# A change to a kernel

A Trainium2 kernel in raw Bass. Each change is traced through the code before it is run; then its result is given, and at the end why.

## The inputs

From the reference program:

~~~python
D_MODEL = 1024
BATCH = 1
SEQ = 1024
DEPTH = 1
DEC_BATCH = 8
DEC_SEQ = 8
PAST_LEN = 4096
PAGE_SIZE = 128
MLA_HEADS = 8
NOPE_DIM = 64
ROPE_DIM = 32
V_DIM = 64
Q_LORA = 384
KV_LORA = 256
MLA_WIDTH = MLA_HEADS * V_DIM
MLA_SCALE = (NOPE_DIM + ROPE_DIM) ** -0.5
ROPE_THETA = 10000.0
Q_BLOCK = 128
CONV_DIM = D_MODEL // 2
CONV_WIDTH = 3
MEM_LEN = 256
X_HEADS = 4
X_HEAD_DIM = 128
X_WIDTH = X_HEADS * X_HEAD_DIM
X_SCALE = X_HEAD_DIM ** -0.5
N_BRANCH = 3
NORM_EPS = 1e-6
DEEPNORM_ALPHA = (2 * DEPTH) ** 0.25
DEEPNORM_BETA = (8 * DEPTH) ** -0.25
NEG_INF = -1e30
SPLIT_SIZES = (Q_LORA, KV_LORA, ROPE_DIM, MLA_WIDTH,
               CONV_DIM, CONV_DIM, CONV_DIM, CONV_DIM,
               X_WIDTH, X_WIDTH, N_BRANCH * D_MODEL)
IN_COLS = int(sum(SPLIT_SIZES))
SPLIT_POINTS = tuple(int(v) for v in np.cumsum(SPLIT_SIZES)[:-1])
kernel_name = "hybrid_mla_shortconv_memxattn_step"
~~~

The reference program's inputs, by name, type and shape:

~~~text
x_prompt: float32 [1, 1024, 1024]
x_sample: float32 [8, 8, 1024]
mem_prompt: float32 [1, 256, 1024]
cache_ckv: float32 [1, 320, 128, 256]
cache_kr: float32 [1, 320, 128, 32]
cache_conv: float32 [1, 8, 2, 512]
cache_mem_k: float32 [1, 8, 256, 4, 128]
cache_mem_v: float32 [1, 8, 256, 4, 128]
page_table: int32 [8, 32]
w_in: float32 [1, 1024, 7328]
q_norm_g: float32 [1, 384]
kv_norm_g: float32 [1, 256]
w_uq: float32 [1, 384, 768]
w_uk: float32 [1, 256, 8, 64]
w_uv: float32 [1, 256, 8, 64]
conv_w: float32 [1, 3, 512]
w_mk: float32 [1, 1024, 512]
w_mv: float32 [1, 1024, 512]
w_p_mla: float32 [1, 512, 1024]
w_p_conv: float32 [1, 512, 1024]
w_p_x: float32 [1, 512, 1024]
w_o: float32 [1, 1024, 1024]
ln_g: float32 [1, 1024]
ln_b: float32 [1, 1024]
~~~

## The kernel

This version passes the check below. Parts that the changes do not touch are left out, as marked.

~~~python
from contextlib import ExitStack
import numpy as np
import concourse.bass as bass
from concourse import mybir
F32 = mybir.dt.float32
F32R = mybir.dt.float32r
I32 = mybir.dt.int32
ALU = mybir.AluOpType
ACT = mybir.ActivationFunctionType
AX = mybir.AxisListType.X
P = 128
BANK = 512
TOP = 229344
D = 1024
KT = D // P
SEQ, DECB, DECS, MEM = 1024, 8, 8, 256
CONV_W = 3
NS = DECB * DECS
T = SEQ + NS
NPT = SEQ // P
NT = NPT + 1
PAST, PAGE = 4096, 128
NPAGES = PAST // PAGE
H, NOPE, ROPE, VD = 8, 64, 32, 64
QK = NOPE + ROPE
HALF = ROPE // 2
QL, KVL = 384, 256
QT, CT = QL // P, KVL // P
MLAW, CONVD, XH, XD = H * VD, D // 2, 4, 128
XW = XH * XD
LAT = QL + KVL + ROPE
# ... lines 32 to 41 left out
C_QX = C_ZC + CONVD
# ... lines 43 to 51 left out
class Map:
    def __init__(self, nc, at):
        self.nc, self.at = nc, at
    def __call__(self, name, shape, dt=F32):
        n = 4
        for s in shape[1:]:
            n *= s
        t = self.nc.alloc_sbuf_tensor_at(name, shape, dt, offset=self.at)
        self.at += (n + 31) // 32 * 32
        return t
def project_latents(nc, ps, a, k, at):
# ... lines 63 to 96 left out
    with ExitStack() as c:
        sem = lambda n: k["sem"]("p1_" + n)
# ... lines 99 to 112 left out
        def _(sp):
            sp.dma_start(k["ident"][:, :], a["ident"]).then_inc(consts, 16)
            def w_dma(u):
# ... lines 116 to 119 left out
                src = w_in[u % KT * P:(u % KT + 1) * P]
                src = src[:, 0:LAT] if u < KT else src[:, C_QX:C_QX + XW]
                sp.dma_start(wr[:, u % RAW, 0:width(u)], src).then_inc(w_got[u % RAW], 16)
            def x_dma(i):
                if i >= 2:
                    sp.wait_ge(turned, i - 1)
                src = a["x_prompt"][0, i * P:(i + 1) * P] if i < NPT else a["x_sample"].rearrange("b s d -> (b s) d")
                sp.dma_start(xs[0:rows(i), i % 2, :], src).then_inc(x_in[i % 2], 16)
# ... lines 128 to 144 left out
            sp.dma_start(gkv[:, :], a["kv_norm_g"].broadcast_to([P, KVL])).then_inc(got, 16)
# ... lines 146 to 206 left out
        def _(act):
            def x_hi(i):
                r = rows(i)
                act.wait_ge(turned, i + 1)
                src = ps[:, 2 * (i % 2):2 * (i % 2) + 2, :].rearrange("p b (j w) -> p (b j) w", w=P)
                nc.scalar.activation(xh[:, :, i * P:i * P + r], src[:, :, 0:r], ACT.Copy).then_inc(xh_done, 1)
            def w_hi(u):
                hi, _, t = halves(u)
                act.wait_ge(w_got[u % RAW], 16 * (u // RAW + 1))
                nc.scalar.activation(hi[:, t, :], wr[:, u % RAW, 0:width(u)], ACT.Copy).then_inc(wh_done, 1)
# ... lines 217 to 244 left out
            for j in range(2):
                nc.scalar.activation(kvh[:, j], k["ukv"][:, j], ACT.Copy).then_inc(kv_split, 1)
# ... lines 247 to 256 left out
        def _(dve):
            dve.memset(k["ssq"][NS:P, NT - 1, :], 1.0).then_inc(zeroed, 2)
# ... lines 259 to 262 left out
            def x_lo(i):
                r = rows(i)
                dve.wait_ge(xh_done, i + 1)
                src = ps[:, 2 * (i % 2):2 * (i % 2) + 2, :].rearrange("p b (j w) -> p (b j) w", w=P)
                tok = slice(i * P, i * P + r)
                dve.tensor_tensor(xl[:, :, tok], src[:, :, 0:r], f32(xh[:, :, tok]), ALU.subtract).then_inc(xl_done, 1)
# ... lines 269 to 317 left out
            dve.tensor_copy(k["cn"][:, :], tok[0:NS, NPT, QL:QL + KVL])
# ... lines 319 to 330 left out
def make_qkv(nc, ps, a, k, at):
# ... lines 332 to 337 left out
    with ExitStack() as c:
        sem = lambda n: k["sem"]("p2_" + n)
# ... lines 340 to 346 left out
        def _(sp):
            sp.dma_start(a["new_ckv_p"][0, 0].rearrange("(t p) c -> p t c", p=P),
                         tok[:, 0:NPT, QL:QL + KVL]).then_inc(out, 16)
            sp.dma_start(a["new_ckv_s"][0].rearrange("b s c -> (b s) c"),
                         tok[0:NS, NPT, QL:QL + KVL]).then_inc(out, 16)
            sp.dma_start(a["new_kr_p"][0, 0].rearrange("(t p) c -> p t c", p=P), kr[:, 0:NPT, :]).then_inc(out, 16)
            sp.dma_start(a["new_kr_s"][0].rearrange("b s c -> (b s) c"), kr[0:NS, NPT, :]).then_inc(out, 16)
# ... lines 354 to 397 left out
        def _(act):
# ... lines 399 to 412 left out
            def keep(i):
# ... lines 414 to 423 left out
                nc.scalar.activation(k["k"][:, i, :, 0:NOPE], ps[:, 6, :].rearrange("p (h n) -> p h n", n=NOPE),
                                     ACT.Copy).then_inc(k_kept, 1)
                act.wait_ge(v_done, i + 1)
                nc.scalar.activation(k["v"][:, i, :, :], ps[:, 7, :].rearrange("p (h n) -> p h n", n=VD),
                                     ACT.Copy).then_inc(v_kept, 1)
# ... lines 429 to 434 left out
        def _(dve):
# ... lines 436 to 447 left out
            def rope(i):
# ... lines 449 to 459 left out
                dve.tensor_tensor(qr, t1[0:r], t2[0:r], ALU.add).then_inc(q_rope, 1)
# ... lines 461 to 469 left out
def prompt_attention(nc, ps, a, k, at):
# ... lines 471 to 476 left out
    PR, PT, LAG = 8, 4, 3
    QB = 2 * P
    pr = m("p3_pr", [P, PR, SEQ])
    pt = m("p3_pt", [P, PT, BANK])
# ... lines 481 to 512 left out
    with ExitStack() as c:
        sem = lambda n: k["sem"]("p3_" + n)
        turned, hi_done, lo_done = sem("turned"), sem("hi_done"), sem("lo_done")
        pt_act, pt_dve = sem("pt_act"), sem("pt_dve")
        scored, maxed, exped, recd, normed = sem("scored"), sem("maxed"), sem("exped"), sem("recd"), sem("normed")
# ... lines 518 to 540 left out
        def _(pe):
            def turn(item):
# ... lines 543 to 546 left out
                for j in range(4):
                    i = (part % 2) * 4 + j
                    src = k["q"][:, i, n * QK:(n + 1) * QK] if part < 2 else k["k"][:, i, n, :]
                    last = pe.transpose(ps[0:QK, 4 + p % 2, j * P:(j + 1) * P], src, k["ident"][:, :])
                last.then_inc(turned, 1)
            def turn_probs(item):
                _, g, m = item
                p = place[item]
                wait_out(pe, ring[p - 2])
                if m == 0:
                    pe.wait_ge(normed, 2 * g + 2)
                for x, (kt, e) in enumerate(members(item)):
                    last = pe.transpose(ps[:, 4 + p % 2, x * P:(x + 1) * P],
                                        pr[:, (2 * g + e) % PR, kt * P:(kt + 1) * P], k["ident"][:, :])
                last.then_inc(turned, 1)
            def scores(n):
                h, i = units[n]
                s, b = h % 2, 2 * (n % 2)
                if n % NPT == 0:
                    pe.wait_ge(lo_done, 4 * h + 3)
                elif n % NPT == 2:
                    pe.wait_ge(lo_done, 4 * h + 4)
                if n >= 2:
                    pe.wait_ge(exped, n - 1)
                q = slice(i * P, (i + 1) * P)
                for ck in range(i // 4 + 1):
                    k0, kn = ck * BANK, min(BANK, (i + 1) * P - ck * BANK)
                    diag = ck == i // 4
                    for j, (x, w) in enumerate(((qh, kh), (qh, kl), (ql, kh))):
                        last = pe.matmul(ps[:, b + ck, 0:kn], x[:, s, q], w[:, s, k0:k0 + kn],
                                         start=(j == 0), stop=(j == 2 and not diag))
                    if diag:
                        last = pe.matmul(ps[:, b + ck, kn - P:kn], id_r[:, :], caus_r[:, :], start=False, stop=True)
                last.then_inc(scored, 1)
            def values(item):
                _, g, m = item
                h, j = blocks[g]
                c = chunk_no[item]
                wait_out(pe, item)
                if m == 0 and g >= 2:
                    pe.wait_ge(y_done, g - 1)
                on = dict(start=(m == 0), stop=(m == j))
                pe.matmul(ps[0:VD, 6 + g % 2, 0:QB], k["v"][:, 2 * m, h, :], pt[:, c % PT, 0:QB], **on)
                q0 = 0 if m < j else P
                last = pe.matmul(ps[VD:2 * VD, 6 + g % 2, q0:QB], k["v"][:, 2 * m + 1, h, :],
                                 pt[:, c % PT, QB:2 * QB - q0], **on)
                last.then_inc(valued, 1)
# ... lines 594 to 617 left out
        def _(act):
            def high(item):
                act.wait_ge(turned, place[item] + 1)
                if item[1] >= 2:
                    act.wait_ge(scored, (item[1] - 1) * NPT)
                src, hi, _ = turn_ends(item)
                nc.scalar.activation(hi, src, ACT.Copy).then_inc(hi_done, 1)
            def keep(item):
# ... lines 626 to 629 left out
                src, dst = chunk_ends(item)
                nc.scalar.activation(dst, src, ACT.Copy).then_inc(pt_act, 1)
            def exp(n):
# ... lines 633 to 637 left out
                src = ps[:, b:b + n_chunks(n), :].rearrange("p b w -> p (b w)")
                nc.scalar.activation(pr[:, n % PR, 0:w], src[:, 0:w], ACT.Exp, bias=nmax[:, n % PR:n % PR + 1],
                                     accum_out=tot[:, n % PR:n % PR + 1]).then_inc(exped, 1)
            def keep_low(g):
# ... lines 642 to 645 left out
                nc.scalar.activation(low[:, g % 2, q0:QB], ps[VD:2 * VD, 6 + g % 2, q0:QB], ACT.Copy).then_inc(low_done, 1)
# ... lines 647 to 663 left out
        def _(dve):
            def lower(item):
                dve.wait_ge(hi_done, turn_no[item] + 1)
                src, hi, lo = turn_ends(item)
                dve.tensor_tensor(lo, src, f32(hi), ALU.subtract).then_inc(lo_done, 1)
            def keep(item):
# ... lines 670 to 673 left out
                src, dst = chunk_ends(item)
                dve.tensor_copy(dst, src).then_inc(pt_dve, 1)
            def row_max(n):
                w, b = (units[n][1] + 1) * P, 2 * (n % 2)
                dve.wait_ge(scored, n + 1)
                if n >= PR:
                    dve.wait_ge(exped, n - PR + 1)
                src = ps[:, b:b + n_chunks(n), :].rearrange("p b w -> p (b w)")
                dve.tensor_reduce(nmax[:, n % PR:n % PR + 1], src[:, 0:w], AX, ALU.max, negate=True).then_inc(maxed, 1)
# ... lines 683 to 687 left out
            def join(g):
# ... lines 689 to 694 left out
                dve.tensor_tensor(out[:, q0:QB], ps[0:VD, 6 + g % 2, q0:QB], low[:, g % 2, q0:QB],
                                  ALU.add).then_inc(y_done, 1)
# ... lines 697 to 723 left out
G = NPAGES // 4
NG = DECB * G
LAG, NAT, RAWR, PRE = G + 2, G + 11, 8, 16
def decode_space(nc, k, at):
# ... lines 728 to 738 left out
    e["raw_in"] = [k["sem"](f"p5_raw_in{j}") for j in range(NAT)]
# ... lines 740 to 754 left out
def cross_prompt(nc, ps, a, k, at, e):
    m = Map(nc, at)
    MT = MEM // P
# ... lines 758 to 761 left out
    kT = m("p4_kT", [P, XH, MEM])
    pr, pt = m("p4_pr", [P, 2, MEM]), m("p4_pt", [P, 2, MT, P])
# ... lines 764 to 770 left out
    with ExitStack() as c:
        sem = lambda n: k["sem"]("p4_" + n)
# ... lines 773 to 777 left out
        k_turned, kt_done = sem("k_turned"), sem("kt_done")
        scored, maxed, exped, recd = sem("scored"), sem("maxed"), sem("exped"), sem("recd")
        p_turned, pt_done, o_done, y_done = sem("p_turned"), sem("pt_done"), sem("o_done"), sem("y_done")
# ... lines 781 to 783 left out
        def _(sp):
            sp.dma_start(e["pages"][:, :], a["page_table"].rearrange("(o b) n -> o (b n)", o=1)
                         .broadcast_to((P, DECB * NPAGES))).then_inc(pages_in, 16)
# ... lines 787 to 799 left out
        def _(pe):
# ... lines 801 to 836 left out
            pe.wait_ge(kt_done, 1)
            pe.wait_ge(kv_kept, 4)
            def values(n):
                i, h = units[n]
                pe.wait_ge(pt_done, n + 1)
                if n >= 2:
                    pe.wait_ge(y_done, n - 1)
                for j in range(MT):
                    last = pe.matmul(ps[:, 7 - 4 * (n % 2), 0:P], pt[:, n % 2, j, :],
                                     mkv[:, 1, j, h * P:(h + 1) * P], start=(j == 0), stop=(j == MT - 1))
                last.then_inc(o_done, 1)
            for n in range(NU + 2):
                if n < NU:
# ... lines 850 to 852 left out
                    pe.matmul(ps[:, 4 + n % 2, 0:MEM], k["qx"][:, h, i * P:(i + 1) * P], kT[:, h, :],
                              start=True, stop=True).then_inc(scored, 1)
                if 1 <= n <= NU:
                    pe.wait_ge(exped, n)
                    if n >= 3:
                        pe.wait_ge(pt_done, n - 2)
                    for j in range(MT):
                        last = pe.transpose(ps[:, 6 - 4 * ((n - 1) % 2), j * P:(j + 1) * P],
                                            pr[:, (n - 1) % 2, j * P:(j + 1) * P], k["ident"][:, :])
                    last.then_inc(p_turned, 1)
                if n >= 2:
                    values(n - 2)
            for i in range(NPT):
# ... lines 866 to 868 left out
                for t in range(XH):
                    last = pe.transpose(ps[:, i % 2, t * P:(t + 1) * P], y[:, i, t * P:(t + 1) * P], k["ident"][:, :])
                last.then_inc(y_turned, 1)
        @block.scalar
        def _(act):
            act.wait_ge(turned, 1)
            nc.scalar.activation(memT[:, :, :].rearrange("p t w -> p (t w)"), ps[:, 0:4, :].rearrange("p b w -> p (b w)"),
                                 ACT.Copy).then_inc(mt_done, 1)
            for n in range(NU + 1):
# ... lines 878 to 885 left out
                if n:
# ... lines 887 to 890 left out
                    nc.scalar.activation(pt[:, q, :, :].rearrange("p j w -> p (j w)"), ps[:, 6 - 4 * q, 0:MEM],
                                         ACT.Copy).then_inc(pt_done, 1)
            for i in range(NPT):
                act.wait_ge(y_turned, i + 1)
                nc.scalar.activation(k["y_x"][:, :, i * P:(i + 1) * P],
                                     ps[:, i % 2, :].rearrange("p (t w) -> p t w", w=P), ACT.Copy).then_inc(y_kept, 1)
        @block.vector
        def _(dve):
            dve.wait_ge(q_turned, 1)
            q = ps[:, 4, :].rearrange("p (h w) -> p h w", w=NS)
# ... lines 901 to 905 left out
            for z in range(2):
                for t in range(CT):
# ... lines 908 to 911 left out
            for j in range(4):
                part = slice(32 * j, 32 * (j + 1))
                last = dve.tensor_scalar(e["rows"][part, :], e["pages"][part, :].rearrange("p (n z) -> p n z", z=4)[:, :, j],
                                         32.0, e["row_in"][part, :], ALU.mult, ALU.add)
            last.then_inc(rows_done, 1)
            for kind in range(2):
                if kind:
                    dve.wait_ge(lat_done, 1)
                    for t in range(CT):
# ... lines 921 to 926 left out
            dve.tensor_copy(kT[:, :, :].rearrange("p h w -> p (h w)"),
                            ps[:, 4:6, :].rearrange("p b w -> p (b w)")).then_inc(kt_done, 1)
            for n in range(NU + 2):
                if n < NU:
                    dve.wait_ge(scored, n + 1)
# ... lines 932 to 955 left out
def load_mem(sp, a, kv, b, done):
    for j, name in enumerate(("cache_mem_k", "cache_mem_v")):
# ... lines 958 to 960 left out
def late_space(nc, k, e):
    late = {}
    m = Map(nc, k["kv_at"])
    late["kv"] = m("p6_kv_early", [P, KV_EARLY, 2, MEM // P, XW])
    assert m.at <= k["dec_at"]
    x_at = TOP - 8 * KT * T
    m = Map(nc, x_at)
    late["xh"], late["xl"] = m("p7_xh", [P, KT, T], F32R), m("p7_xl", [P, KT, T], F32R)
    def x_free(part, t):
        lo = x_at + 4 * T * (part * KT + t) - e["end"]
        slots = range(lo // (16 * KVL), min((lo + 4 * T - 1) // (16 * KVL), NAT - 1) + 1)
        return max(max(n for n in range(NG) if n % NAT == s) for s in slots) + 1
    late["x_free"] = x_free
    return late
# ... lines 975 to 986 stand in the diff
    ptn = m("p5_ptn", [NS, 2, R])
    qc, qr = m("p5_qc", [P, 2, CT, R]), m("p5_qr", [P, 2, 4, R])
    gmax, nmax, mh = m("p5_gmax", [P, 2, G + 2]), m("p5_nmax", [P, 2]), m("p5_mh", [P, 2])
    tots, tot, rec = m("p5_tots", [P, 2, G + 1]), m("p5_tot", [P, 2]), m("p5_rec", [R, 2])
# ... lines 991 to 996 stand in the diff
        turned, kt_done = sem("turned"), sem("kt_done")
        r_turned, rt_done = sem("r_turned"), sem("rt_done")
        q_ready, cleared = sem("q_ready"), sem("cleared")
        scored, s_done = sem("scored"), sem("s_done")
        upper, shifted, low_max, maxed, exped = (sem("upper"), sem("shifted"), sem("low_max"), sem("maxed"),
                                                 sem("exped"))
# ... lines 1003 to 1008 stand in the diff
        @block.sync
        def _(sp):
            regs = [sp.alloc_register(f"page{j}") for j in range(4)]
            for n in range(PRE, NG):
                if n >= NAT:
                    sp.wait_ge(pv_done, n - NAT + 1)
                load_pages(sp, a, e, regs, n)
                b = n - (NG - 2 * G)
                if 0 <= b < KV_EARLY:
                    load_mem(sp, a, late["kv"][:, b], b, k["kv_early"][b])
            for part, t in X_EARLY:
                sp.wait_ge(pv_done, late["x_free"](part, t))
                load_x(sp, k, late, part, t)
        @block.tensor
        def _(pe):
            def turn(n):
                s = n % NAT
                pe.wait_ge(raw_in[s], 64 * (n // NAT + 1))
                for t in range(CT):
                    u = CT * n + t
                    if u >= 3:
                        pe.wait_ge(kt_done, u - 2)
                    for j in range(4):
                        last = pe.transpose(ps[:, u % 3, j * P:(j + 1) * P], raw_c[:, s, j, t * P:(t + 1) * P],
                                            k["ident"][:, :])
                    last.then_inc(turned, 1)
            def turn_side(n):
                p = n - LAG
                if n in side_of:
                    pe.wait_ge(rt_done, side_of[n])
                for x in (n + 2, n + 3):
                    if x < NG:
                        pe.wait_ge(raw_r_in[x % RAWR], 16 * (x // RAWR + 1))
                        last = pe.transpose(ps[:, 3, x % 2 * P:(x % 2 + 1) * P], raw_r[:, x % RAWR, :], k["ident"][:, :])
# ... lines 1043 to 1054 stand in the diff
                bank = 4 + it % 2
                pe.wait_ge(q_ready, b + 1)
                if it >= 2:
                    pe.wait_ge(s_done, it - 1)
                for t in range(CT):
                    u = CT * n + t
                    pe.wait_ge(kt_done, u + 1)
                    for e in range(2):
                        pe.matmul(ps[e * R:(e + 1) * R, bank, 0:HK], qc[:, q, t, :], kT[:, u % 8, e * HK:(e + 1) * HK],
                                  start=(t == 0), stop=False)
                pe.wait_ge(rt_done, n // 2 + 1)
                for f in range(2):
                    for e in range(2):
                        last = pe.matmul(ps[e * R:(e + 1) * R, bank, f * P:(f + 1) * P], qr[:, q, 2 * e + f, :],
                                         rT[:, n % 4, :], start=False, stop=(f == 1))
                last.then_inc(scored, 1)
                if g == G - 1:
                    it += 1
                    pe.wait_ge(s_done, it - 1)
                    o = ps[0:R, 4 + it % 2, 0:NS]
                    for t in range(CT):
                        pe.matmul(o, qc[:, q, t, :], k["cnT"][:, t, :], start=(t == 0), stop=False)
# ... lines 1077 to 1123 stand in the diff
        def _(act):
            def copies(n):
                for t in range(CT):
                    u = CT * n + t
                    act.wait_ge(turned, u + 1)
                    if n >= 4:
                        act.wait_ge(scored, item((n - 4) // G, (n - 4) % G) + 1)
                    nc.scalar.activation(kT[:, u % 8, :], ps[:, u % 3, :], ACT.Copy).then_inc(kt_done, 1)
            def exps(b, g):
                act.wait_ge(maxed, b + 1)
                if g == -1 and b >= 2:
                    act.wait_ge(tot_done, b - 1)
                r = R if g < 0 else P
                x = sn[:, b % 2, :] if g < 0 else sc[:, (b * G + g) % NAT, :]
                nc.scalar.activation(x, x, ACT.Exp, bias=nmax[0:r, b % 2:b % 2 + 1],
                                     accum_out=tots[0:r, b % 2, g + 1:g + 2]).then_inc(exped, 1)
            copies(0)
            copies(1)
            for n in STEPS:
                b, g = n // G, n % G
# ... lines 1144 to 1161 stand in the diff
                s = b % 2
                if b >= 2:
                    dve.wait_ge(scored, item(b - 2, G) + 1)
                tok = slice(b * DECS, (b + 1) * DECS)
                for t in range(CT):
                    dve.tensor_copy(qc[:, s, t, :].rearrange("p (h w) -> p h w", w=DECS), qlat[:, t, :, tok])
                for j in range(4):
                    part = slice(j * ROPE, (j + 1) * ROPE)
                    last = dve.tensor_copy(qr[part, s, j, :].rearrange("p (h w) -> p h w", w=DECS), qrope[part, :, tok])
                last.then_inc(q_ready, 1)
            def side(n):
                p = n - LAG
                dve.wait_ge(r_turned, side_of.get(n, 0) + 1)
                if n + 2 < NG:
                    if n >= 2:
                        dve.wait_ge(scored, item((n - 1) // G, (n - 1) % G) + 1)
                    x = (n + 2) % 4
# ... lines 1179 to 1190 stand in the diff
                dve.wait_ge(scored, it + 1)
                if n >= NAT:
                    dve.wait_ge(p_turned, (n - NAT) // 2 + 1)
                if g == 0 and b >= 2:
                    dve.wait_ge(maxed, b - 1)
                dve.tensor_tensor_reduce(sc[:, n % NAT, :], ps[:, 4 + it % 2, 0:HK], zero[:, :], 1.0, -3e38,
                                         ALU.add, ALU.max, gmax[:, b % 2, g:g + 1]).then_inc(s_done, 1)
                if g == G - 1:
                    it += 1
# ... lines 1200 to 1203 left out
                    dve.tensor_reduce(mh[R:P, s:s + 1], gmax[R:P, s, 0:G], AX, ALU.max).then_inc(upper, 1)
                    dve.wait_ge(scored, it + 1)
                    if b >= 2:
                        dve.wait_ge(p_turned, (b - 2) * G // 2 + 1)
                    dve.tensor_tensor_reduce(sn[:, s, :], ps[0:R, 4 + it % 2, 0:NS], mask[:, b, :], 1.0, -3e38,
                                             ALU.add, ALU.max, gmax[0:R, s, G:G + 1]).then_inc(s_done, 1)
                    dve.wait_ge(upper, b + 1)
                    if b >= 2:
                        dve.wait_ge(low_max, b - 1)
                    dve.tensor_copy(gmax[0:R, s, G + 1:G + 2], mh[R:P, s:s + 1]).then_inc(shifted, 1)
                    dve.wait_ge(shifted, b + 1)
                    dve.wait_ge(s_done, it + 1)
                    if b >= 2:
                        dve.wait_ge(exped, (b - 1) * (G + 1))
                    dve.tensor_reduce(nmax[0:R, s:s + 1], gmax[0:R, s, :], AX, ALU.max, negate=True).then_inc(low_max, 1)
# ... lines 1219 to 1228 stand in the diff
                if b >= 2:
                    dve.wait_ge(tot_shift, b - 1)
                    dve.wait_ge(o_normed, b - 1)
                dve.tensor_reduce(tot[:, s:s + 1], tots[:, s, :], AX, ALU.add).then_inc(tot_done, 1)
                dve.wait_ge(tot_done, b + 1)
                dve.tensor_copy(tlow[:, s:s + 1], tot[R:P, s:s + 1]).then_inc(tot_shift, 1)
                dve.wait_ge(tot_shift, b + 1)
                dve.tensor_tensor(tsum[:, s:s + 1], tot[0:R, s:s + 1], tlow[:, s:s + 1], ALU.add).then_inc(tot_sum, 1)
                dve.wait_ge(tot_sum, b + 1)
# ... lines 1238 to 1246 stand in the diff
            dve.memset(zero[:, :], 0.0)
            dve.memset(qr[:, :, :, :], 0.0)
            dve.memset(tots[:, :, :], 0.0).then_inc(cleared, 1)
# ... lines 1250 to 1261 stand in the diff
                for x in (n, n + 1):
                    if x < NG:
# ... lines 1264 to 1273 stand in the diff
        def _(pool):
            for n in range(RAWR, NG):
                pool.wait_ge(r_turned, (n - RAWR) // 2 + 1)
                gather_rotary(nc, a, e, n)
def merge_jobs():
    jobs = []
    for br, z0 in ((1, C_ZC), (2, C_ZX), (0, C_ZM)):
        for j in range(4):
            if br == 1:
# ... lines 1283 to 1289 left out
def merge_units(jobs):
    return [(j, u) for j, job in enumerate(jobs) for u in range(1 if job[0] == "proj" else 2)]
def merge_space(nc, k, at, late):
    e = {}
    m = Map(nc, at)
# ... lines 1295 to 1299 left out
    e["st"] = m("p7_st", [P, 4, 2 + 2 * DECB])
# ... lines 1301 to 1303 left out
    e["cc"], e["ccT"] = m("p7_cc", [2 * DECB, CONVD]), m("p7_ccT", [P, 4, 2 * DECB])
# ... lines 1305 to 1318 left out
def cross_decode(nc, ps, a, k, at, e):
    m = Map(nc, at)
# ... lines 1321 to 1324 left out
    MT = MEM // P
    R = P // XH
    kv_late = m("p6_kv", [P, DECB - KV_EARLY, 2, MT, XW])
    kT = m("p6_kT", [P, 2, XH, MEM])
    q = m("p6_q", [P, DECB, XH, R])
    pr = m("p6_pr", [P, 2, MEM])
    assert m.at <= k["kv_at"]
    pt = Map(nc, e["pt_at"])("p6_pt", [P, 2, MT, P])
    m = Map(nc, e["spare_at"])
# ... lines 1334 to 1338 left out
    with ExitStack() as c:
        sem = lambda n: k["sem"]("p6_" + n)
        kv_in = k["kv_early"] + [sem(f"kv_in{b}") for b in range(KV_EARLY, DECB)]
        cleared, q_done = sem("cleared"), sem("q_done")
        k_turned, kt_low, kt_high, scored, maxed, exped, recd = (
            sem("k_turned"), sem("kt_low"), sem("kt_high"), sem("scored"), sem("maxed"), sem("exped"), sem("recd"))
        p_turned, pt_done, o_done, o_kept, o_turned, y_kept = (sem("p_turned"), sem("pt_done"), sem("o_done"),
                                                               sem("o_kept"), sem("o_turned"), sem("y_kept"))
# ... lines 1347 to 1349 left out
        def in_step(stages):
            for b, stage in stages:
                if 0 <= b < DECB:
                    stage(b)
        @block.sync
        def _(sp):
            def w_dma(v):
                sp.dma_start(wr[:, v], w_in_unit(a, jobs, units[v])).then_inc(w_got[v], 16)
            for b in range(KV_EARLY, DECB):
# ... lines 1359 to 1369 left out
        def _(pe):
            def turn(b):
# ... lines 1372 to 1375 left out
                for h in range(XH):
                    for j in range(MT):
                        last = pe.transpose(ps[:, 2 * (b % 2) + h // 2, (h % 2) * MEM + j * P:(h % 2) * MEM + (j + 1) * P],
                                            kv(b)[:, 0, j, h * P:(h + 1) * P], k["ident"][:, :])
                last.then_inc(k_turned, 1)
            def scores(b):
                pe.wait_ge(kt_low, b + 1)
                pe.wait_ge(kt_high, b + 1)
                if b == 0:
                    pe.wait_ge(q_done, XH)
                if b:
                    pe.wait_ge(exped, b)
                for h in range(XH):
                    last = pe.matmul(ps[h * R:(h + 1) * R, 4, 0:MEM], q[:, b, h, :], kT[:, b % 2, h, :], start=True,
                                     stop=True, tile_position=(0, h * R))
                last.then_inc(scored, 1)
            def turn_probs(b):
                pe.wait_ge(exped, b + 1)
                if b:
                    pe.wait_ge(pt_done, b)
                for j in range(MT):
                    last = pe.transpose(ps[:, 5, j * P:(j + 1) * P], pr[:, b % 2, j * P:(j + 1) * P], k["ident"][:, :])
                last.then_inc(p_turned, 1)
            def values(b):
                pe.wait_ge(pt_done, b + 1)
                if b:
                    pe.wait_ge(o_kept, b)
                for j in range(MT):
                    for h in range(XH):
                        last = pe.matmul(ps[h * R:(h + 1) * R, 6, 0:XD], pt[:, b % 2, j, h * R:(h + 1) * R],
                                         kv(b)[:, 1, j, h * XD:(h + 1) * XD], start=(j == 0), stop=(j == MT - 1),
                                         tile_position=(0, h * R))
                last.then_inc(o_done, 1)
            def turn_out(b):
                pe.wait_ge(o_kept, b + 1)
                if b:
                    pe.wait_ge(y_kept, b)
                pe.transpose(ps[:, 7, 0:P], o[:, b % 2, :], k["ident"][:, :]).then_inc(o_turned, 1)
            def turn_conv():
                pe.wait_ge(got, 16 * (1 + CONV_W))
                pe.wait_ge(kt_low, DECB - 1)
# ... lines 1417 to 1425 left out
        def _(act):
            def keys(b):
                act.wait_ge(k_turned, b + 1)
                if b >= 2:
                    act.wait_ge(scored, b - 1)
                nc.scalar.activation(kT[:, b % 2, 2:4, :].rearrange("p h w -> p (h w)"), ps[:, 2 * (b % 2) + 1, :],
                                     ACT.Copy).then_inc(kt_high, 1)
            def exps(b):
                act.wait_ge(maxed, b + 1)
                if b >= 2:
                    act.wait_ge(p_turned, b - 1)
                    act.wait_ge(recd, b - 1)
                nc.scalar.activation(pr[:, b % 2, :], ps[:, 4, 0:MEM], ACT.Exp, bias=nmax[:, b % 2:b % 2 + 1],
                                     accum_out=tot[:, b % 2:b % 2 + 1]).then_inc(exped, 1)
            def keep_probs(b):
# ... lines 1441 to 1443 left out
                nc.scalar.activation(pt[:, b % 2, :, :].rearrange("p j w -> p (j w)"), ps[:, 5, 0:MT * P],
                                     ACT.Copy).then_inc(pt_done, 1)
# ... lines 1446 to 1451 left out
        def _(dve):
            dve.memset(q[:, :, :, :], 0.0).then_inc(cleared, 1)
            dve.wait_ge(cleared, 1)
            for h in range(XH):
                dve.tensor_copy(q[:, :, h, 0:DECS],
                                k["qx_s"][:, h, :].rearrange("p (b s) -> p b s", s=DECS)).then_inc(q_done, 1)
            def keys(b):
                dve.wait_ge(k_turned, b + 1)
                if b >= 2:
                    dve.wait_ge(scored, b - 1)
                dve.tensor_copy(kT[:, b % 2, 0:2, :].rearrange("p h w -> p (h w)"), ps[:, 2 * (b % 2), :]
                                ).then_inc(kt_low, 1)
            def maxima(b):
                dve.wait_ge(scored, b + 1)
# ... lines 1466 to 1474 left out
            def normalise(b):
                dve.wait_ge(o_done, b + 1)
                dve.wait_ge(recd, b + 1)
                if b >= 2:
                    dve.wait_ge(o_turned, b - 1)
                dve.tensor_scalar(o[:, b % 2, :], ps[:, 6, 0:XD], rec[:, b % 2:b % 2 + 1], None, ALU.mult
                                  ).then_inc(o_kept, 1)
            def keep_y(b):
                dve.wait_ge(o_turned, b + 1)
                src = ps[:, 7, 0:P].rearrange("p (h w) -> p h w", w=R)
                dve.tensor_copy(k["y_x"][:, :, SEQ + b * DECS:SEQ + (b + 1) * DECS], src[:, :, 0:DECS]).then_inc(y_kept, 1)
# ... lines 1486 to 1496 left out
def merge(nc, ps, a, k, e):
# ... lines 1498 to 1526 left out
    TAIL = next(g for g, (n, _) in enumerate(pieces) if jobs[n][:2] == ("proj", 0))
    WO = 2 * KT
    with ExitStack() as c:
        sem = lambda n: k["sem"]("p7_" + n)
# ... lines 1531 to 1547 left out
        def _(sp):
# ... lines 1549 to 1566 left out
            sp.dma_start(a["new_conv_s"][0].rearrange("b k c -> (b k) c"), cst[2:2 + 2 * DECB, :]).then_inc(out_c, 16)
# ... lines 1568 to 1619 left out
        def _(act):
            def w_o_high(w):
                v = NU + w
                act.wait_ge(w_got[v % RAW], 16 * (v // RAW + 1))
                if w == 0:
                    act.wait_ge(piece_done, TAIL)
                nc.scalar.activation(oh[:, w // 2, wo_part(w)[1]], wr[:, v % RAW].rearrange("p t c -> p (t c)"),
                                     ACT.Copy).then_inc(oh_done, 1)
            for g, (n, i) in enumerate(pieces):
                kind, br, d, _ = jobs[n]
                (t0, tn), s = PIECES[i], staged_before[g]
                if g >= TAIL:
                    act.wait_ge(zed, g - TAIL + 1)
                    nc.scalar.activation(mh[:, d, t0:t0 + tn], stage[:, s % ST, 0:tn], ACT.Copy).then_inc(mh_done, 1)
# ... lines 1634 to 1648 left out
                nc.scalar.activation(stage[:, s % ST, 0:tn], ps[:, g % 8, 0:tn],
                                     ACT.Sigmoid if kind == "gate" else ACT.Copy).then_inc(freed, 1)
# ... lines 1651 to 1657 left out
        def _(pool):
# ... lines 1659 to 1669 left out
            for i in range(NT):
                r = rows(i)
                pool.wait_ge(scaled, i + 1)
                nc.gpsimd.tensor_tensor(hb[0:r, i % 2, :], hb[0:r, i % 2, :], b_b[0:r, :], ALU.add).then_inc(ready, 1)
        @block.vector
        def _(dve):
# ... lines 1676 to 1688 left out
            def m_low(g):
                n, i = pieces[g]
                d, (t0, tn), s = jobs[n][2], PIECES[i], staged_before[g]
                dve.wait_ge(mh_done, g - TAIL + 1)
                dve.tensor_tensor(ml[:, d, t0:t0 + tn], stage[:, s % ST, 0:tn], f32(mh[:, d, t0:t0 + tn]),
                                  ALU.subtract).then_inc(ml_done, 1)
            for g, (n, i) in enumerate(pieces):
# ... lines 1696 to 1698 left out
                if g >= TAIL:
# ... lines 1700 to 1706 left out
                    if g >= TAIL + ST:
                        dve.wait_ge(ml_done, g - TAIL - ST + 1)
                    dve.tensor_tensor(z, ps[:, g % 8, 0:tn], gy[:, j, t0:t0 + tn], ALU.mult).then_inc(freed, 1)
                    dve.wait_ge(freed, g + 1)
                    dve.tensor_tensor(z, z, mt[:, j, t0:t0 + tn], ALU.add).then_inc(zed, 1)
# ... lines 1712 to 1723 left out
                if kind == "h":
# ... lines 1725 to 1751 left out
                    dve.tensor_copy(st[:, j, 2:2 + 2 * DECB].rearrange("p (b k) -> p b k", k=2),
                                    pd[:, :, DECS:DECS + 2]).then_inc(conv_step, 1)
# ... lines 1754 to 1780 left out
                elif kind == "proj":
# ... lines 1782 to 1788 left out
                    else:
# ... lines 1790 to 1793 left out
                        dve.tensor_tensor(dst, dst, x, ALU.add).then_inc(summed, 1)
# ... lines 1795 to 1799 left out
            dve.tensor_copy(cst[:, :], ps[0:2 + 2 * DECB, 7, :]).then_inc(st_kept, 1)
            dve.wait_ge(ln_in, 32)
            for i in range(NT):
# ... lines 1803 to 1809 left out
                src = ps[0:r, 2 * s:2 * s + 2, :].rearrange("p b w -> p (b w)")
                dve.scalar_tensor_tensor(out=h, in0=xr[0:r, s, :], scalar=ALPHA, in1=src, op0=ALU.mult,
                                         op1=ALU.add).then_inc(h_done, 1)
# ... lines 1813 to 1819 left out
                dve.tensor_scalar(one(ve), mv[0:r, s, 1:2], EPS, None, ALU.add).then_inc(eps_in, 1)
# ... lines 1821 to 1826 left out
def hybrid_step(nc, a):
    with ExitStack() as c:
        ps = c.enter_context(nc.psum_tensor("ps", [P, 8, BANK], F32))
        keep = Map(nc, (nc.sbuf_base + 63) // 32 * 32)
        sems = []
        def sem(name):
            sems.append(nc.alloc_semaphore(name=name))
            return sems[-1]
# ... lines 1835 to 1841 left out
        k = {"ident": keep("ident", [P, P]), "sem": sem, "stored": stored, "kv_early": kv_early, "x_back": x_back}
# ... lines 1843 to 1879 left out
def tables():
    pos = np.zeros((NT, P), np.float32)
    pos[:NPT] = np.arange(SEQ, dtype=np.float32).reshape(NPT, P)
    pos[NPT, :NS] = np.tile(PAST + np.arange(DECS, dtype=np.float32), DECB)
# ... lines 1884 to 1919 left out
~~~

## The check

Each version is built for the chip and then run in the instruction-level simulator with its race detector on. The run must end, and the outputs must be finite and agree with the reference within bounds. A version can fail by a data race, a semaphore race, a deadlock, NaN or inf, wrong values, a read of memory that it has not written, or a refusal by the build. The simulator fills memory that was never written with NaN and refuses most reads of bytes that still belong to an earlier tile. The race detector takes semaphore waits and drains, with what follows from them, as order. Queue order serves between TensorE's matmuls and transposes, except in the row-tile case below; on another engine it does not order a compute instruction's write after an earlier compute instruction's read, whatever the distance. It also counts as data races, when nothing orders them, two engines on one PSUM bank and 32-partition quadrant, reads included; two matmuls from different row tiles of one tiling mode into one bank and quadrant; and two Pool instructions in which different Q7 cores both read or both write the same 16 partitions, the cores being counted from each operand's start partition. A wait on an engine's compute instruction covers its earlier compute instructions. Most reads of SBUF or PSUM bytes last written under another tensor's name are refused, padding included.

## Change 1, to the kernel above

~~~diff
--- before.py
+++ after.py
@@ -975,12 +975,14 @@
 def decode_attention(nc, ps, a, k, at, e, late):
     m = Map(nc, at)
     STEPS = range(0, NG + LAG + 2, 2)
-    side_of = {n: j + 1 for j, n in enumerate(n for n in STEPS if n + 2 < NG or (n - LAG) % G == 0)}
+    side_of = {n: j + 1 for j, n in enumerate(n for n in STEPS if n + 2 < NG or (n - LAG) % G == 0 and n < NG + LAG)}
     R = H * DECS
     HK = BANK // 2
     raw_c, raw_r, raw_in, raw_r_in = e["raw_c"], e["raw_r"], e["raw_in"], e["raw_r_in"]
     qlat, qrope, mask, wuv = e["qlat"], e["qrope"], e["mask"], k["ukv"][:, 1]
-    kT, rT = m("p5_kT", [P, 8, BANK]), m("p5_rT", [P, 4, P])
+    kT = m("p5_kT", [P, 8, BANK])
+    k["rT_at"] = m.at
+    rT = m("p5_rT", [P, 4, P])
     sc, zero = m("p5_sc", [P, NAT, HK]), m("p5_zero", [P, HK])
     sn = m("p5_sn", [R, 2, NS])
     pt = m("p5_pt", [P, 2, 2, P])
@@ -991,6 +993,12 @@
     tlow, tsum = m("p5_tlow", [R, 2]), m("p5_tsum", [R, 2])
     olow, osum = m("p5_olow", [R, KVL]), m("p5_osum", [R, KVL])
     oT = m("p5_oT", [P, CT, H, NS])
+    pt_tail = Map(nc, k["rT_at"])("p5_pt_tail", [P, 2, 2, P])
+    TAIL = NG - LAG
+    def probs_at(p):
+        return (1, pt_tail) if p > TAIL and p // 2 % 2 == (TAIL // 2 + 1) % 2 else (6, pt)
+    def acc(b):
+        return 0 if b == DECB - 1 else 7
     assert m.at <= k["kv_at"]
     with ExitStack() as c:
         sem = lambda n: k["sem"]("p5_" + n)
@@ -1003,6 +1011,7 @@
         tot_done, tot_shift, tot_sum, recd = sem("tot_done"), sem("tot_shift"), sem("tot_sum"), sem("recd")
         p_turned, pt_done = sem("p_turned"), sem("pt_done")
         pv_done, olow_done, osum_done = sem("pv_done"), sem("olow_done"), sem("osum_done")
+        o_turned, o_placed = sem("o_turned"), sem("o_placed")
         o_normed, y_done = sem("o_normed"), sem("y_done")
         block = c.enter_context(nc.Block())
         item = lambda b, g: b * (G + 1) + g
@@ -1043,12 +1052,15 @@
                 if 0 <= p < NG and p % G == 0:
                     pe.wait_ge(exped, p // G * (G + 1) + 1)
                     last = pe.transpose(ps[0:NS, 3, 2 * P:2 * P + R], sn[:, p // G % 2, :], k["ident"][0:R, 0:R])
-                if p >= G and p % G == 0:
-                    pe.wait_ge(o_normed, p // G)
-                    for t in range(CT):
-                        w = slice((5 + t) * R, (6 + t) * R)
-                        last = pe.transpose(ps[:, 3, w], osum[:, t * P:(t + 1) * P], k["ident"][0:R, 0:R])
+                if G <= p < NG - G and p % G == 0:
+                    last = turn_out(p // G - 1)
                 last.then_inc(r_turned, 1)
+            def turn_out(b):
+                pe.wait_ge(o_normed, b + 1)
+                for t in range(CT):
+                    w = slice((5 + t) * R, (6 + t) * R)
+                    last = pe.transpose(ps[:, 3, w], osum[:, t * P:(t + 1) * P], k["ident"][0:R, 0:R])
+                return last
             def scores(n):
                 b, g = n // G, n % G
                 it, q = item(b, g), b % 2
@@ -1077,47 +1089,64 @@
                     pe.matmul(o, qr[0:ROPE, q, 0, :], k["krT"][:, :], start=False, stop=True).then_inc(scored, 1)
             def turn_probs(p):
                 pe.wait_ge(exped, p // G * (G + 1) + 3 + p % G)
-                if p:
+                if 0 < p <= TAIL:
                     pe.wait_ge(pt_done, p // 2)
+                elif p == TAIL + 2:
+                    pe.wait_ge(kt_done, CT * NG)
+                elif p:
+                    pe.wait_ge(pt_done, p // 2 - 1)
                 for w in range(4):
-                    last = pe.transpose(ps[:, 6, w * P:(w + 1) * P], sc[:, (p + w // 2) % NAT, w % 2 * P:(w % 2 + 1) * P],
+                    last = pe.transpose(ps[:, probs_at(p)[0], w * P:(w + 1) * P], sc[:, (p + w // 2) % NAT, w % 2 * P:(w % 2 + 1) * P],
                                         k["ident"][:, :])
                 last.then_inc(p_turned, 1)
             def values(n):
                 b, g = n // G, n % G
                 pe.wait_ge(pt_done, n // 2 + 1)
+                to, held = acc(b), probs_at(n - n % 2)[1]
                 if g == 0:
-                    if b:
+                    if 0 < b < DECB - 1:
                         pe.wait_ge(osum_done, b)
-                    pe.matmul(ps[0:R, 7, 0:KVL], ptn[:, b % 2, :], k["cn"][:, :], start=True, stop=False)
+                    pe.matmul(ps[0:R, to, 0:KVL], ptn[:, b % 2, :], k["cn"][:, :], start=True, stop=False)
                 for f in range(2):
                     for e in range(2):
-                        last = pe.matmul(ps[e * R:(e + 1) * R, 7, 0:KVL], pt[:, n % 2, f, e * R:(e + 1) * R],
+                        last = pe.matmul(ps[e * R:(e + 1) * R, to, 0:KVL], held[:, n % 2, f, e * R:(e + 1) * R],
                                          raw_c[:, n % NAT, 2 * e + f, :], start=(g == 0 and f == 0 and e == 1),
                                          stop=(g == G - 1 and f == 1))
                 last.then_inc(pv_done, 1)
             turn(0)
             turn(1)
             turn_side(-2)
-            for n in STEPS:
+            for n in range(0, NG, 2):
                 p = n - LAG
                 for x in (n + 2, n + 3):
                     if x < NG:
                         turn(x)
                 if n in side_of:
                     turn_side(n)
-                if 0 <= p < NG:
+                if p >= 0:
                     turn_probs(p)
                 for x in (n, n + 1):
-                    if x < NG:
-                        scores(x)
+                    scores(x)
                 for x in (p, p + 1):
-                    if 0 <= x < NG:
+                    if x >= 0:
                         values(x)
-            pe.wait_ge(rt_done, len(side_of) + 1)
+            turn_probs(TAIL)
+            for p in range(TAIL, NG, 2):
+                if p + 2 < NG:
+                    turn_probs(p + 2)
+                if p + LAG in side_of:
+                    turn_side(p + LAG)
+                values(p)
+                values(p + 1)
+                if p == NG - G:
+                    pe.wait_ge(rt_done, side_of[p + LAG] + 1)
+                    turn_out(DECB - 2).then_inc(o_turned, 1)
+            pe.wait_ge(o_placed, 1)
+            turn_out(DECB - 1).then_inc(o_turned, 1)
+            pe.wait_ge(o_placed, 2)
             for h in range(H):
                 for t in range(CT):
-                    last = pe.matmul(ps[0:VD, 0, h * NS:(h + 1) * NS], wuv[:, t, h * VD:(h + 1) * VD], oT[:, t, h, :],
+                    last = pe.matmul(ps[0:VD, 2, h * NS:(h + 1) * NS], wuv[:, t, h * VD:(h + 1) * VD], oT[:, t, h, :],
                                      start=(t == 0), stop=(t == CT - 1))
             last.then_inc(y_done, 1)
         @block.scalar
@@ -1144,18 +1173,21 @@
                 for x in (n + 2, n + 3):
                     if x < NG:
                         copies(x)
-                if G <= n < NG + G:
+                if G <= n < NG:
                     if g == 0:
                         exps(b - 1, -1)
                     exps(b - 1, g)
                     exps(b - 1, g + 1)
+                if n == NG:
+                    for g in range(-1, G):
+                        exps(DECB - 1, g)
                 p = n - LAG + 1
                 if 0 <= p < NG and p % G == G - 1:
                     s = p // G
                     act.wait_ge(pv_done, (s + 1) * G)
                     if s:
                         act.wait_ge(osum_done, s)
-                    nc.scalar.activation(olow[:, :], ps[R:2 * R, 7, 0:KVL], ACT.Copy).then_inc(olow_done, 1)
+                    nc.scalar.activation(olow[:, :], ps[R:2 * R, acc(s), 0:KVL], ACT.Copy).then_inc(olow_done, 1)
         @block.vector
         def _(dve):
             def queries(b):
@@ -1179,12 +1211,14 @@
                     last = dve.tensor_copy(rT[:, x:x + 2, :].rearrange("p g w -> p (g w)"), ps[:, 3, 0:2 * P])
                 if 0 <= p < NG and p % G == 0:
                     last = dve.tensor_copy(ptn[:, p // G % 2, :], ps[0:NS, 3, 2 * P:2 * P + R])
-                if p >= G and p % G == 0:
-                    b = p // G - 1
-                    src = ps[:, 3, 5 * R:(5 + CT) * R].rearrange("p (t h w) -> p t h w", h=H, w=DECS)
-                    for t in range(CT):
-                        last = dve.tensor_copy(oT[:, t, :, b * DECS:(b + 1) * DECS], src[:, t])
+                if G <= p < NG - G and p % G == 0:
+                    last = place_out(p // G - 1)
                 last.then_inc(rt_done, 1)
+            def place_out(b):
+                src = ps[:, 3, 5 * R:(5 + CT) * R].rearrange("p (t h w) -> p t h w", h=H, w=DECS)
+                for t in range(CT):
+                    last = dve.tensor_copy(oT[:, t, :, b * DECS:(b + 1) * DECS], src[:, t])
+                return last
             def keep_scores(n):
                 b, g = n // G, n % G
                 it = item(b, g)
@@ -1219,10 +1253,15 @@
                     dve.wait_ge(low_max, b + 1)
                     dve.tensor_copy(nmax[R:P, s:s + 1], nmax[0:R, s:s + 1]).then_inc(maxed, 1)
             def probs(p):
+                bank, held = probs_at(p)
                 dve.wait_ge(p_turned, p // 2 + 1)
-                if p:
+                if 0 < p <= TAIL:
                     dve.wait_ge(pv_done, p)
-                dve.tensor_copy(pt[:, :, :, :].rearrange("p g f w -> p (g f w)"), ps[:, 6, :]).then_inc(pt_done, 1)
+                elif p == TAIL + 2:
+                    dve.wait_ge(scored, DECB * (G + 1))
+                elif p:
+                    dve.wait_ge(pv_done, p - 2)
+                dve.tensor_copy(held[:, :, :, :].rearrange("p g f w -> p (g f w)"), ps[:, bank, :]).then_inc(pt_done, 1)
             def total(b):
                 s = b % 2
                 dve.wait_ge(exped, (b + 1) * (G + 1))
@@ -1238,9 +1277,11 @@
                 dve.reciprocal(rec[:, s:s + 1], tsum[:, s:s + 1]).then_inc(recd, 1)
             def finish(b):
                 dve.wait_ge(olow_done, b + 1)
-                if b:
+                if b == DECB - 1:
+                    dve.wait_ge(o_turned, 1)
+                elif b:
                     dve.wait_ge(rt_done, side_of[b * G + LAG] + 1)
-                dve.tensor_tensor(osum[:, :], ps[0:R, 7, 0:KVL], olow[:, :], ALU.add).then_inc(osum_done, 1)
+                dve.tensor_tensor(osum[:, :], ps[0:R, acc(b), 0:KVL], olow[:, :], ALU.add).then_inc(osum_done, 1)
                 dve.wait_ge(osum_done, b + 1)
                 dve.wait_ge(recd, b + 1)
                 dve.tensor_scalar(osum[:, :], osum[:, :], rec[:, b % 2:b % 2 + 1], None, ALU.mult).then_inc(o_normed, 1)
@@ -1250,12 +1291,12 @@
             dve.wait_ge(cleared, 1)
             queries(0)
             side(-2)
-            for n in STEPS:
+            for n in range(0, NG, 2):
                 b, g = n // G, n % G
                 p = n - LAG
                 if n in side_of:
                     side(n)
-                if 0 <= p < NG:
+                if p >= 0:
                     probs(p)
                     if p % G == 4:
                         total(p // G)
@@ -1264,10 +1305,24 @@
                         keep_scores(x)
                 if g == 4 and b + 1 < DECB:
                     queries(b + 1)
-                if 0 <= p < NG and p % G == G - 2:
+                if p >= 0 and p % G == G - 2:
                     finish(p // G)
+            probs(TAIL)
+            for p in range(TAIL + 2, NG, 2):
+                probs(p)
+                if p + LAG in side_of:
+                    side(p + LAG)
+                if p == NG - G + 2:
+                    finish(DECB - 2)
+                    dve.wait_ge(o_turned, 1)
+                    place_out(DECB - 2).then_inc(o_placed, 1)
+                if p == NG - G + 4:
+                    total(DECB - 1)
+            finish(DECB - 1)
+            dve.wait_ge(o_turned, 2)
+            place_out(DECB - 1).then_inc(o_placed, 1)
             dve.wait_ge(y_done, 1)
-            src = ps[0:VD, 0, :].rearrange("p (j z w) -> p j z w", z=2, w=NS)
+            src = ps[0:VD, 2, :].rearrange("p (j z w) -> p j z w", z=2, w=NS)
             for z in range(2):
                 dve.tensor_copy(k["y_mla"][z * VD:(z + 1) * VD, :, SEQ:T], src[:, :, z, :])
         @block.gpsimd
~~~

### Trace

1. Hunks in order.
 - `side_of` drops n = 74; `rT` is allocated separately and its offset saved in `k["rT_at"]`.
 - `pt_tail` is laid over `rT`; `TAIL`, `probs_at` and `acc` choose PSUM bank 1 or 6 for turned probabilities and bank 0 or 7 for the sum.
 - New semaphores `o_turned`, `o_placed`.
 - PE: `turn_out` is split from `turn_side`; `turn_probs` and `values` get tail waits, banks and buffers; the main loop stops at n = 62, then a tail loop runs; the last product goes to bank 2.
 - ACT: all exps of b = 7 run at n = 64; `olow` reads `acc(s)`.
 - DVE: `place_out` is split off; `probs` and `finish` get new waits; the main loop ends at 62, then a tail loop of `probs`, `side`, `finish`, `total`, `place_out`.

2. Constants: G = 8, NG = 64, LAG = 10, NAT = 19, so TAIL = 54. `side_of` holds 0, 2, ..., 60 as 1..31, and 66 as 32. n = 74 fails `n < NG + LAG`. `probs_at`: `(TAIL // 2 + 1) % 2` is 28 % 2 = 0, so p = 56 and 60 use (1, `pt_tail`); 54, 58 and 62 use (6, `pt`). Both engines and `values` call the same function; `n - n % 2` turns 57 into 56.

3. Space and names. `rT` [P, 4, P] and `pt_tail` [P, 2, 2, P] are both 2048 bytes per partition at one offset, so nothing grows. Is `rT` still being read when `probs(56)` writes `pt_tail`? Its wait `dve.wait_ge(scored, DECB * (G + 1))` asks for 72, and item(7, 8) = 71 is the 72nd increment, so every score matmul is done. All of `pt_tail` is written by `probs(56)` under its own name before `values(56)` waits `pt_done` 29. Closed.

4. Reuse of probability banks. `turn_probs(54)` waits `pt_done` 27, that is `probs(52)`. `turn_probs(56)` into bank 1 waits `kt_done` 128, the last key copy, which also frees banks 0 and 2. `turn_probs(58)` waits 28 (bank 6 read by `probs(54)`), 60 waits 29 (bank 1 read by `probs(56)`), 62 waits 30. The buffers: `probs(58)` waits `pv_done` 56, which covers `values(55)` on `pt`; `probs(60)` waits 58, which covers `values(57)` on `pt_tail`; `probs(62)` waits 60. Each count matches its last reader.

5. Exps of b = 7. The block `if n == NG` runs g = -1..7, giving `exped` 64..72. `turn_probs(56)` needs 66 and `turn_probs(62)` needs 63+3+6 = 72. The exps need `maxed` 8, from the DVE main loop at n = 62, and `tot_done` 6, from `total(5)` at p = 44. ACT then copies `olow` for s = 6 at `pv_done` 56. PE reaches `values(55)` after `turn_probs(56)`, whose exps stand earlier on ACT. No cycle there.

6. The tail as a chain of waits, for deadlock. PE at p = 56: `turn_probs(58)`, `turn_side(66)`, `values(56)`, `values(57)`, wait `rt_done` 33, `turn_out(6)` waiting `o_normed` 7. DVE at 56: `probs(56)`, `side(66)` waiting `r_turned` 33. At 58: `probs(58)`, `finish(6)`, which needs `olow_done` 7 and `rt_done` side_of[58]+1 = 31, then `o_turned` 1. PE has issued `turn_probs(58)` before `turn_out(6)`, so DVE reaches `finish(6)`; `turn_out(6)` follows, and DVE goes on to `probs(60)`. At the end: `finish(7)`, `turn_out(7)`, `place_out(7)`, `o_placed` 2, final matmuls, `y_done`. It terminates.

7. Who writes `ptn` for b = 7, and what orders the read? `side(66)` has p = 56 and executes `last = dve.tensor_copy(ptn[:, p // G % 2, :], ps[0:NS, 3, 2 * P:2 * P + R])`, filling `ptn[:, 1, :]`, then `last.then_inc(rt_done, 1)`, value 33. The reader is in `values(56)`: `pe.matmul(ps[0:R, to, 0:KVL], ptn[:, b % 2, :], k["cn"][:, :], start=True, stop=False)`, with b = 7, slot 1. Its waits: `pe.wait_ge(pt_done, n // 2 + 1)` = 29, and `if 0 < b < DECB - 1` is false. `pt_done` 29 comes from `probs(56)`.

8. Does `pt_done` 29 cover the `ptn` copy? In the main loop it does: for every step `if n in side_of: side(n)` stands before `probs(p)`, so the probs increment follows the copy. In the DVE tail the order is `probs(p)` and then `if p + LAG in side_of: side(p + LAG)`. So `probs(56)` increments to 29 before `side(66)` is issued. A wait on an engine's compute instruction covers its earlier compute instructions, not later ones.

9. Could another PE wait cover it? `turn_probs(58)` waits `exped` 68 and `pt_done` 28. `turn_side(66)` waits `rt_done` side_of[66] = 32, the previous side copy (n = 60), and `exped` 64. `pe.wait_ge(rt_done, side_of[p + LAG] + 1)` = 33 stands after `values(56)` and `values(57)`. ACT exps depend on `maxed` 8, given before the tail. Nothing carries 33 to the matmul. Moreover `side(66)` needs `r_turned` 33, which PE raises by the transpose just in front of `values(56)`, so the DVE copy can only begin once that transpose has finished, while the PE may stream its next matmul directly. Slot 1 of `ptn` still holds b = 5's probabilities at that point. Read and write of the same SBUF bytes on two engines are unordered on every schedule.

10. Remaining places. Bank 3: `turn_side(66)` after `rt_done` 32, `turn_out(6)` after 33, `turn_out(7)` after `o_placed` 1; closed. Bank 0 as sum of b = 7: the key copies are complete by `kt_done` 128, and `olow` takes partitions 64..127 while `osum` reads 0..63, after `pv_done` 64 through `olow_done` 8. `osum` is overwritten by `finish(7)` only after `o_turned` 1. `olow` for s = 7 waits `osum_done` 7. Bank 2 is idle by then. The transposes write fp32 to PSUM, and DVE and ACT read it there, which the Trainium skill's page "PSUM — Partial Sum Buffer" allows. `oT` is complete at `o_placed` 2.

11. Weighing: step 9 gives a missing order between DVE's write of `ptn[:, 1, :]` and PE's read in `values(56)`. The run otherwise ends; wrong sample outputs for b = 7 could follow, but the race detector would meet the unordered pair first. No build refusal or deadlock was found. The forecast is a data race.

Verdict before the run: it fails with a data race (chance of passing: 4 in 100).

### Result

The version failed with a data race.

~~~text
RaceCondition: Single-core race (core 0)
WRITE(p5_ptn_6124) without proper synchronization with prior op READ(p5_ptn_6124) which is PE instruction #3788, but this WRITE is only synchronized with PE instructions through #3787.
Prior Instruction I-9841 :  PE Matmult wait:S[p5_pt_done]>=29 out=[dt.float32@ps_set:[[4096, 64], [1, 256]]] in=[dt.float32@cn_60_set:[[256, 64], [1, 256]], dt.float32@p5_ptn_6124_set+64:[[128, 64], [1, 64]]] start_tensor_calc=True stop_tensor_calc=False tile_size=(64, 64) tile_position=(0, 0) 
Current Instruction I-11121 : DVE TensorCopy wait:S[p5_r_turned]>=33 out=[dt.float32@p5_ptn_6124_set+64:[[128, 64], [1, 64]]] in=[dt.float32@ps_set+1792:[[4096, 64], [1, 64]]]  update:S[p5_rt_done]++1
~~~

## Trying a fix

Steps 7 to 9 found it: I-9841 is the `ptn` matmul of `values(56)`, waiting `p5_pt_done` 29; I-11121 is `side(66)`'s copy after `r_turned` 33. The repair must put that copy before `probs(56)`, as the main loop does, so count 29 covers it.

~~~diff
--- before.py
+++ after.py
@@ -1310,7 +1310,7 @@
             probs(TAIL)
             for p in range(TAIL + 2, NG, 2):
-                probs(p)
                 if p + LAG in side_of:
                     side(p + LAG)
+                probs(p)
                 if p == NG - G + 2:
                     finish(DECB - 2)
~~~

`pt_done` 29 now follows the `ptn` copy. The new risk is a cycle: `side(66)` waits `r_turned` 33, and before raising it PE needs only `pt_done` 28, `rt_done` 32, `exped` 68 and the values through 55, none of which needs `probs(56)`. The counts of `rt_done` and `pt_done` stay the same. Bank, buffer and `osum` waits in the tail recount correctly; a fault hidden behind the first remains possible. Chance of passing: 91 in 100.

The patched version passed the check.

The pass confirms the moved call and that the tail finishes; the patched version was not run on a chip. It cures the fault. `probs(56)` now also stands behind the one transpose of `turn_side(66)`, through the copy's wait for `r_turned` 33. A PE wait for `rt_done` 33 before `values(56)` would also serve. The forecast's "PE needs only" is too narrow: `turn_probs(56)` also waits `kt_done` 128, which does not need `probs(56)` either.

## Why change 1 failed

The check's rule decides: a wait on an engine's compute instruction covers its earlier compute instructions, not its later ones. Before the change, every trip of the DVE loop that ran both calls had `side(n)` before `probs(p)`, so `pt_done` also covered the `ptn` copy.

A chip could be harmed too. The Trainium skill's page "Trainium Architecture — The Big Picture" calls unsynchronised concurrent access to the same memory a real hazard, and the matmul could take b = 5's probabilities from slot 1. No run on a chip is shown, so wrong values there are inferred.

The trace in hindsight. The forecast of a data race was right, and steps 7 to 9 decided it. Recounting gives the same numbers: `side_of[66]` is 32, `exped` for `turn_probs(58)` is 68, and `scored` reaches 72. The patched version differs from the failing one only in the order of two calls. Its pass bears out in the simulator what steps 3 to 6 and 10 closed: `pt_tail` over `rT`, banks 0, 1 and 2, and the other waits of the tail.

To carry over. When a loop's tail is peeled into a separate loop, compare the order of producers on each engine with the main loop. A semaphore that one producer raises may also have been the only cover for another producer issued before it.
